# A change to a kernel

A Trainium2 kernel in Tile. Each change is traced through the code before it is run; then its result is given, and at the end why.

## The inputs

From the reference program:

~~~python
D_MODEL = 1024
BATCH = 1
SEQ = 1024
DEPTH = 1
HEAD_DIM = 64
ROPE_THETA = 10000.0
NORM_EPS = 1e-6
NEG_INF = -1e30
FORCE_SCORE = 1e9
DIFF_HEADS = 4
DIFF_VDIM = 2 * HEAD_DIM
DIFF_Q_BLOCK = 128
NSA_HEADS = 8
NSA_KV_GROUPS = 2
NSA_HPG = NSA_HEADS // NSA_KV_GROUPS
CMP_LEN = 32
CMP_STRIDE = 16
CMP_HIDDEN = 4 * HEAD_DIM
SEL_LEN = 64
SEL_TOPK = 16
WINDOW = 512
NSA_Q_BLOCK = 64
D_FF = int(math.ceil(8 * D_MODEL / 3 / 256)) * 256
DIFF_QK = DIFF_HEADS * 2 * HEAD_DIM
DIFF_V = DIFF_HEADS * DIFF_VDIM
NSA_Q = NSA_HEADS * HEAD_DIM
NSA_KV = NSA_KV_GROUPS * HEAD_DIM
NSA_GATES = 3 * NSA_HEADS
MERGE_GATES = 2 * D_MODEL
IN_SPLITS = (DIFF_QK, DIFF_QK, DIFF_V, NSA_Q, NSA_KV, NSA_KV, NSA_KV, NSA_KV, NSA_KV, NSA_KV, NSA_GATES, MERGE_GATES)
IN_DIM = sum(IN_SPLITS)
A_WIDTH = DIFF_V
B_WIDTH = NSA_HEADS * HEAD_DIM
kernel_name = "hybrid_diffattn_nsa_block"
_drawn_inputs = setup_inputs
def setup_inputs(seed: int = 0) -> dict:
    key = jax.random.key(seed)
    ks = jax.random.split(key, 22)
    def nrm(k, shape, scale):
        return jax.random.normal(k, shape, jnp.float32) * scale
    return {
        "x": nrm(ks[0], (BATCH, SEQ, D_MODEL), 1.0),
        "positions": jnp.tile(jnp.arange(SEQ, dtype=jnp.int32)[None, :], (BATCH, 1)),
        "attn_norm_g": 1.0 + nrm(ks[1], (DEPTH, D_MODEL), 0.02),
        "w_in": nrm(ks[2], (DEPTH, D_MODEL, IN_DIM), D_MODEL ** -0.5),
        "diff_lambda": nrm(ks[3], (DEPTH, 4, HEAD_DIM), 0.1),
        "diff_subln_g": 1.0 + nrm(ks[4], (DEPTH, DIFF_VDIM), 0.02),
        "cmp_pe_k": nrm(ks[5], (DEPTH, CMP_LEN, HEAD_DIM), 0.1),
        "cmp_pe_v": nrm(ks[6], (DEPTH, CMP_LEN, HEAD_DIM), 0.1),
        "cmp_k_w1": nrm(ks[7], (DEPTH, CMP_LEN * HEAD_DIM, CMP_HIDDEN), (CMP_LEN * HEAD_DIM) ** -0.5),
        "cmp_k_w2": nrm(ks[8], (DEPTH, CMP_HIDDEN, HEAD_DIM), CMP_HIDDEN ** -0.5),
        "cmp_v_w1": nrm(ks[9], (DEPTH, CMP_LEN * HEAD_DIM, CMP_HIDDEN), (CMP_LEN * HEAD_DIM) ** -0.5),
        "cmp_v_w2": nrm(ks[10], (DEPTH, CMP_HIDDEN, HEAD_DIM), CMP_HIDDEN ** -0.5),
        "w_branch_a": nrm(ks[11], (DEPTH, A_WIDTH, D_MODEL), A_WIDTH ** -0.5),
        "w_branch_b": nrm(ks[12], (DEPTH, B_WIDTH, D_MODEL), B_WIDTH ** -0.5),
        "w_out": nrm(ks[13], (DEPTH, D_MODEL, D_MODEL), D_MODEL ** -0.5),
        "ffn_norm_g": 1.0 + nrm(ks[14], (DEPTH, D_MODEL), 0.02),
        "w_gate": nrm(ks[15], (DEPTH, D_MODEL, D_FF), D_MODEL ** -0.5),
        "w_up": nrm(ks[16], (DEPTH, D_MODEL, D_FF), D_MODEL ** -0.5),
        "w_down": nrm(ks[17], (DEPTH, D_FF, D_MODEL), D_FF ** -0.5),
        "final_norm_g": 1.0 + nrm(ks[18], (D_MODEL,), 0.02),
    }
def setup_inputs(seed=0):
    import zlib
    import numpy as np
    out = dict(_drawn_inputs(seed))
    spreads = {}
    factors = {'attn_norm_g': 3.133,
     'diff_lambda': 8.0,
     'diff_subln_g': 6.299,
     'cmp_pe_k': 8.0,
     'cmp_pe_v': 3.65,
     'cmp_k_w1': 2.866,
     'cmp_k_w2': 2.907,
     'ffn_norm_g': 4.174,
     'final_norm_g': 2.9}
    for name, (base, spread) in spreads.items():
        noise = np.random.default_rng([zlib.crc32(name.encode()), seed]).standard_normal(out[name].shape)
        drawn = base * np.exp(spread * noise) if base else spread * noise
        out[name] = jnp.asarray(drawn.astype(out[name].dtype))
    for name, factor in factors.items():
        out[name] = (out[name] * factor).astype(out[name].dtype)
    return out
~~~

## The kernel

This version passes the check below. Parts that the changes do not touch are left out, as marked.

~~~python
import math
from contextlib import ExitStack
import concourse.bass as bass
import concourse.tile as tile
from concourse import mybir
from concourse._compat import with_exitstack
F32 = mybir.dt.float32
R = mybir.dt.float32r
I32 = mybir.dt.int32
BF = mybir.dt.bfloat16
AF = mybir.ActivationFunctionType
OP = mybir.AluOpType
AX = mybir.AxisListType.X
PSUM = bass.MemoryType.PSUM
S = 1024
OPTB = lambda br, j: False
SCA = lambda br, j: False
JORD = (3, 0, 2, 1)
MGF = lambda n, N: N * ((n + 1) / N) ** 1.0
TK = dict(schedule_with_timeline_sim=True)
D = 1024
NT = S // 128
KD = D // 128
HD = 64
DH = 4
NH = 8
NC = 63
DFF = 2816
NF = DFF // 128
EPS = 1e-6
BIG = 1e30
LAM_INIT = 0.8 - 0.6 * math.exp(-0.3 * 0)
QSCALE = -(HD ** -0.5)
COL_DQ, COL_DK, COL_DV, COL_NQ = 0, 512, 1024, 1536
COL_KC, COL_KS, COL_GATE, COL_MG = 2048, 2304, 2816, 2840
INV_FREQ = [1.0, 0.7498942017555237, 0.5623413324356079, 0.4216965138912201, 0.3162277638912201,
# ... lines 37 to 43 left out
def pieces(value, bits, n):
    out, rest = [], value
    for _ in range(n):
        e = math.floor(math.log2(rest)) - bits + 1
        p = math.floor(rest / 2.0 ** e) * 2.0 ** e
        out.append(p)
        rest -= p
    return out
def bcast_rows(ap, n, extra=()):
    return bass.AP(tensor=ap.tensor, offset=ap.offset, ap=[[0, 128], [1, n]])
@with_exitstack
def hybrid_block(ctx: ExitStack, tc: tile.TileContext, x, positions, attn_norm_g, w_in, diff_lambda,
                 diff_subln_g, cmp_pe_k, cmp_pe_v, cmp_k_w1, cmp_k_w2, cmp_v_w1, cmp_v_w2, w_branch_a,
                 w_branch_b, w_out, ffn_norm_g, w_gate, w_up, w_down, final_norm_g, out):
    nc = tc.nc
    V, A, G, T = nc.vector, nc.scalar, nc.gpsimd, nc.tensor
    x, out = x[0], out[0]
    w_in, w_branch_a, w_branch_b, w_out = w_in[0], w_branch_a[0], w_branch_b[0], w_out[0]
    w_gate, w_up, w_down = w_gate[0], w_up[0], w_down[0]
    mg_dram = [tc.dram_tile((128, S), F32, name="mgd%d" % i) for i in range(2 * KD)]
    ya_dram = [tc.dram_tile((128, S), F32, name="yad%d" % i) for i in range(DH)]
    def pool(name, bufs=1, **kw):
        return tc.tile_pool(name=name, bufs=bufs, reuse_waits="tile", **kw)
    const = ctx.enter_context(pool("const"))
    ident = const.tile([128, 128], F32, name="ident")
    G.memset(ident, 0.0)
    G.affine_select(ident, ident, pattern=[[-1, 128]], compare_op=OP.not_equal, fill=1.0, base=0,
                    channel_multiplier=1)
    causal = const.tile([128, 128], F32, name="causal")
    winmask = const.tile([128, 128], F32, name="winmask")
    G.memset(causal, 0.0)
    G.affine_select(causal, causal, pattern=[[-1, 128]], compare_op=OP.is_ge, fill=BIG, base=0,
                    channel_multiplier=1)
    G.memset(winmask, 0.0)
    G.affine_select(winmask, winmask, pattern=[[1, 128]], compare_op=OP.is_gt, fill=BIG, base=0,
                    channel_multiplier=-1)
    epst = const.tile([128, 1], F32, name="epst")
    V.memset(epst, EPS)
    identb = const.tile([128, 128], BF, name="identb")
    causalb = const.tile([128, 128], BF, name="causalb")
    winb = const.tile([128, 128], BF, name="winb")
    G.tensor_copy(identb, ident)
    G.tensor_copy(causalb, causal)
    G.tensor_copy(winb, winmask)
    def mm3(ps, pairs):
        n = len(pairs)
        for i, ((ah, al), (bh, bl)) in enumerate(pairs):
            T.matmul(ps, ah, bh, start=(i == 0), stop=False)
            T.matmul(ps, ah, bl, start=False, stop=False)
            last = T.matmul(ps, al, bh, start=False, stop=(i == n - 1))
        return last
    def rsqrt(pool, shape, ss, scale, name):
        a = pool.tile(shape, F32, name=name + "_a", bufs=2)
        r = pool.tile(shape, F32, name=name + "_r", bufs=2)
        t = pool.tile(shape, F32, name=name + "_t", bufs=2)
        A.activation(t, ss, AF.Sqrt, scale=scale, bias=epst)
        V.tensor_scalar(a, ss, scale, EPS, op0=OP.mult, op1=OP.add)
# ... lines 101 to 109 left out
    def norm_transpose(pool, psum, ptag, srcs, gain, dst_h, dst_l, tcol, eng=G, ubufs=2, ss=None):
        n = len(srcs)
        known = ss is not None
        if not known:
            ss = pool.tile([128, 2], F32, name="ss", bufs=2)[:, :n]
        sq = pool.tile([128, D], F32, name="sq", bufs=1) if eng is G else None
        us = [pool.tile([128, D], F32, name="u", bufs=ubufs) for _ in srcs]
        for i, src in enumerate(srcs):
            if eng is G:
                G.tensor_mul(us[i], src, gain)
            if not known:
                A.activation(sq if eng is G else us[i], src, AF.Square, accum_out=ss[:, i:i + 1])
        r = rsqrt(pool, [128, n], ss, 1.0 / D, "nrm%d" % n)
        for i, (src, u) in enumerate(zip(srcs, us)):
# ... lines 124 to 126 left out
            else:
                V.scalar_tensor_tensor(u, src, ri, gain, op0=OP.mult, op1=OP.mult)
            tp = psum.tile([128, KD, 128], F32, name=ptag, bufs=2)
            for k in range(KD):
                T.transpose(tp[:, k, :], u[:, k * 128:(k + 1) * 128], ident)
            hs = dst_h[:, :, tcol:tcol + 128]
            A.activation(hs, tp, AF.Copy)
            V.tensor_sub(dst_l[:, :, tcol:tcol + 128], tp, hs)
            tcol += 128
    att = ctx.enter_context(ExitStack())
# ... lines 137 to 140 left out
    uh = ac.tile([128, KD, S], R, name="uh")
    ul = ac.tile([128, KD, S], R, name="ul")
    ropeC = ac.tile([128, NT, 2, HD], F32, name="ropeC")
    ropeS = ac.tile([128, NT, 2, HD], F32, name="ropeS")
    nlam = ac.tile([128, 1], F32, name="nlam")
    gsub = ac.tile([128, 128], F32, name="gsub")
# ... lines 147 to 149 left out
    def tr_tile():
        return psum.tile([128, 4, 128], F32, name="tr", bufs=pcfg["tr"])
    def mm_tile(n):
        t = psum.tile([128, 512], F32, name="mm", bufs=pcfg["mm"])
        return t[:, :n]
    def s_tile():
        return psum.tile([128, 1024], F32, name="s", bufs=2)
    def chunks(w):
        return [(c, min(512, w - c)) for c in range(0, w, 512)]
    def load_weights(wp, parts, cap, rawbufs=1):
        width = sum(n for _, n in parts)
        whs, wls = [], []
        for k0 in range(0, KD, 2):
            if k0 % 4 == 0:
                raw = wp.tile([128, 4, cap], F32, name="pw_raw", bufs=rawbufs)[:, :, :width]
                c = 0
                for c0, n in parts:
                    nc.sync.dma_start(raw[:, :, c:c + n], w_in[k0 * 128:(k0 + 4) * 128, c0:c0 + n].rearrange(
                        "(k p) n -> p k n", p=128))
                    c += n
            rk = raw[:, k0 % 4:k0 % 4 + 2]
            wh = wp.tile([128, 2, cap], R, name="pw_h%d" % k0)[:, :, :width]
            wl = wp.tile([128, 2, cap], R, name="pw_l%d" % k0)[:, :, :width]
            V.tensor_copy(wh, rk)
            V.tensor_sub(wl, rk, wh)
            whs += [wh[:, 0], wh[:, 1]]
            wls += [wl[:, 0], wl[:, 1]]
        return whs, wls
    def project(w, tb, n):
        ps = mm_tile(n)
        ts = slice(tb * 128, (tb + 1) * 128)
        pst_last[0] = mm3(ps, [((uh[:, k, ts], ul[:, k, ts]), (w[0][k], w[1][k])) for k in range(KD)])
        return ps
    def rope_parts(ps, shape, C, Sn):
        n = math.prod(shape)
        v1 = work.tile([128, 256], F32, name="t1")[:, :n]
        v2 = work.tile([128, 256], F32, name="t2")[:, :n]
        if len(shape) == 3:
            v1, v2, pv = [v.rearrange("p (a b c) -> p a b c", a=shape[0], b=shape[1]) for v in (v1, v2, ps)]
        else:
            v1, v2, pv = [v.rearrange("p (a c) -> p a c", a=shape[0]) for v in (v1, v2, ps)]
        V.tensor_mul(v1, pv, C)
        V.tensor_mul(v2[..., 0:32], pv[..., 32:64], Sn[..., 0:32])
        V.tensor_mul(v2[..., 32:64], pv[..., 0:32], Sn[..., 32:64])
        return v1, v2
    def split_pair(dst, src, eng=V):
        hi = dst[..., 0, :]
        eng.tensor_copy(hi.bitcast(R), src)
        eng.tensor_sub(dst[..., 1, :], src, hi)
    def flat(ap):
        return ap.rearrange("p a b -> p (a b)")
    dwx = ExitStack()
    dw = dwx.enter_context(pool("dw"))
    def head_weights(h):
        return load_weights(dw, [(COL_DQ + h * 128, 128), (COL_DK + h * 128, 128), (COL_DV + h * 128, 128)], 384,
                            rawbufs=2)
    with pool("setup", side="right") as sp:
        posi = sp.tile([128, NT], I32, name="posi")
        nc.scalar.dma_start(posi, positions[0].rearrange("(t p) -> p t", p=128))
        xts = [sp.tile([128, D], F32, name="xt", bufs=4)]
        nc.sync.dma_start(xts[0], x[0:128, :])
        gB = sp.tile([128, D], F32, name="gB")
        nc.scalar.dma_start(gB, bcast_rows(attn_norm_g[0], D))
        warm = sp.tile([128, 1], F32, name="warm")
        V.memset(warm, 1.0)
        A.activation(warm, warm, AF.Sqrt)
        inv = sp.tile([128, 32], F32, name="inv")
        for i, f in enumerate(INV_FREQ):
            G.memset(inv[:, i:i + 1], f)
        pos = sp.tile([128, NT], F32, name="pos")
        V.tensor_copy(pos, posi)
        sh = [128, NT, 32]
        ang = sp.tile(sh, F32, name="ang")
        kk = sp.tile(sh, F32, name="kk")
        kb = sp.tile(sh, F32, name="kb")
        magic = 1.5 * 2.0 ** 23
        def cycles(dst, src):
            V.tensor_scalar(dst, src, 1.0 / (2.0 * math.pi), magic, op0=OP.mult, op1=OP.add)
            V.tensor_scalar(dst, dst, magic, None, op0=OP.subtract)
        def rope_angles():
# ... lines 230 to 251 left out
        for tbs in ((0,), (1,), (2, 3), (4, 5), (6, 7)):
            for tb in tbs:
                if tb > 0:
                    xts.append(sp.tile([128, D], F32, name="xt", bufs=4))
                    nc.sync.dma_start(xts[tb], x[tb * 128:(tb + 1) * 128, :])
            if tbs[0] == 1:
                w0 = head_weights(0)
# ... lines 259 to 262 left out
    with pool("da", bufs=2) as da, pool("mgp") as mgp:
        st = {}
        def d_project(n):
            h, i = divmod(n, NT)
            if i == 0:
                st["w"] = w0 if h == 0 else head_weights(h)
                st["kT", h] = da.tile([128, 2, S], R, name="kT")
                st["vv", h] = da.tile([128, NT, 2, 128], R, name="vv")
# ... lines 271 to 274 left out
            t1, t2 = rope_parts(ps[:, :256], (2, 2, HD), ropeC[:, i, :, None, :].to_broadcast(shp),
                                ropeS[:, i, :, None, :].to_broadcast(shp))
            A.activation(vv[:, i, 0], ps[:, 256:384], AF.Copy)
            V.tensor_sub(vv[:, i, 1], ps[:, 256:384], vv[:, i, 0])
            qd = da.tile([128, 2, 2, HD], F32, name="qd")
            for d_ in range(2):
                G.tensor_add(qd[:, :, d_], t1[:, 0], t2[:, 0])
            kf = da.tile([128, 2, HD], F32, name="kf")
            G.tensor_add(kf, t1[:, 1], t2[:, 1])
            ks = da.tile([128, 2, 2, HD], F32, name="ks")
            split_pair(ks, kf, G)
            st["qk", n] = (qd, ks)
        def d_transpose(n):
            h, i = divmod(n, NT)
            qd, ks = st.pop(("qk", n))
            tp = tr_tile()
            for c in range(2):
                T.transpose(tp[:, c], flat(qd[:, c]), ident)
                T.transpose(tp[:, 2 + c], flat(ks[:, c]), ident)
            qh = da.tile([128, 2, 128], R, name="qh")
            ql = da.tile([128, 2, 128], R, name="ql")
            A.activation(qh, tp[:, 0:2], AF.Copy)
            V.tensor_sub(ql, tp[:, 0:2], qh)
            A.activation(st["kT", h][:, :, i * 128:(i + 1) * 128], tp[:, 2:4], AF.Copy)
            st["q", n] = (qh, ql)
        def d_scores(n):
            h, i = divmod(n, NT)
            W = (i + 1) * 128
            qh, ql = st.pop(("q", n))
            kT = st["kT", h]
            mn = da.tile([128, 2], F32, name="mn")
            sm = da.tile([128, 2], F32, name="sm")
            rc = da.tile([128, 2], F32, name="rc")
            p0 = da.tile([128, S], F32, name="p0")[:, :W]
# ... lines 309 to 325 left out
        def d_values(n):
            h, i = divmod(n, NT)
            p0 = st.pop(("p", n))
            if i == 0:
                st["y", h] = (da.tile([128, NT, 128], F32, name="yraw"), da.tile([128, NT], F32, name="yss"))
            yraw, yss = st["y", h]
            o = psum.tile([128, 256], F32, name="o", bufs=1)
            parts = []
            for b0 in range(0, i + 1, 4):
# ... lines 335 to 338 left out
                ah = da.tile([128, 4, 128], R, name="ah")
                al = da.tile([128, 4, 128], R, name="al")
# ... lines 341 to 348 left out
            ot = da.tile([128, 128], F32, name="ot")
# ... lines 350 to 352 left out
        def d_norm(h):
            yraw, yss = st.pop(("y", h))
            rs = rsqrt(da, [128, NT], yss, 1.0 / 128, "sub")
            V.tensor_scalar(rs, rs, 1.0 - LAM_INIT, None, op0=OP.mult)
            for i in range(NT):
                V.scalar_tensor_tensor(yraw[:, i], yraw[:, i], rs[:, i:i + 1], gsub, op0=OP.mult, op1=OP.mult)
            nc.gpsimd.dma_start(ya_dram[h], flat(yraw))
        def lam_scalar():
            lam = da.tile([128, 4, HD], F32, name="lam", bufs=1)
            nc.gpsimd.dma_start(flat(lam), bcast_rows(diff_lambda[0], 4 * HD))
            nc.gpsimd.dma_start(gsub, bcast_rows(diff_subln_g[0], 128))
            lp = da.tile([128, 2, HD], F32, name="lp", bufs=1)
            ls = da.tile([128, 2], F32, name="ls", bufs=1)
            V.tensor_mul(lp, lam[:, 0:4:2, :], lam[:, 1:4:2, :])
            V.tensor_reduce(ls, lp, op=OP.add, axis=AX)
            A.activation(ls, ls, AF.Exp)
            V.tensor_sub(nlam, ls[:, 1:2], ls[:, 0:1])
            V.tensor_scalar(nlam, nlam, -LAM_INIT, None, op0=OP.add)
        def merge_unit(u):
            blk, half = divmod(u, 2)
            if half == 0:
                raw = mgp.tile([128, KD, 128], F32, name="mg_raw")
                wh = mgp.tile([128, KD, 128], R, name="mg_h", bufs=2)
                wl = mgp.tile([128, KD, 128], R, name="mg_l", bufs=2)
                c0 = COL_MG + blk * 128
                nc.sync.dma_start(raw, w_in[:, c0:c0 + 128].rearrange("(k p) n -> p k n", p=128))
                V.tensor_copy(wh, raw)
                V.tensor_sub(wl, raw, wh)
                st["mg"] = (wh, wl)
            wh, wl = st["mg"]
            hs = slice(half * 512, half * 512 + 512)
            with tc.issue_after(st["last"].ins):
                ps = psum.tile([128, 512], F32, name="mg", bufs=1)
                mm3(ps, [((wh[:, k], wl[:, k]), (uh[:, k, hs], ul[:, k, hs])) for k in range(KD)])
            mst = mgp.tile([128, 512], F32, name="mg_st", bufs=2)
            A.activation(mst, ps, AF.Copy)
            nc.gpsimd.dma_start(mg_dram[blk][:, hs], mst)
        N = DH * NT
        mg_done = [0]
        def mg_target(n):
            return int(MGF(n, N) + 1e-6)
        for n in range(-2, N):
# ... lines 395 to 404 left out
            if n >= 0:
                while mg_done[0] < mg_target(n):
                    merge_unit(mg_done[0])
                    mg_done[0] += 1
                if n >= NT and n % NT == 0:
                    d_norm(n // NT - 1)
        d_norm(DH - 1)
    dwx.close()
    pst.close()
# ... lines 414 to 417 left out
    gates = nks.tile([128, NT, 24], F32, name="gates")
    kC = nks.tile([128, 2, 2, HD], R, name="kC")
    vC = nks.tile([128, 2, 2, 128], R, name="vC")
    cmask = nks.tile([128, NT, HD], BF, name="cmask")
    nka = att.enter_context(pool("nka", side="right"))
    kNs, vNs = [], []
    def kv_tiles(pl, j):
        vNs.append(pl.tile([128, NT, 2, 2, HD], R, name="vN%d" % j))
        kNs.append(pl.tile([128, 2, 2, S], R, name="kN%d" % j))
# ... lines 427 to 432 left out
    pe = cp.tile([128, 2, 2, HD], F32, name="pe")
    for j, src in enumerate((cmp_pe_k, cmp_pe_v)):
        for var in range(2):
            nc.gpsimd.dma_start(pe[:, j, var, :], bass.AP(
                tensor=src.tensor, offset=src.offset + var * 16 * HD, ap=[[0, 8], [HD, 16], [1, HD]]))
    cm32 = cp.tile([128, NT, HD], F32, name="cm32")
    G.memset(cm32, 0.0)
    G.affine_select(cm32, cm32, pattern=[[128, NT], [-16, HD]], compare_op=OP.is_ge, fill=BIG, base=-31,
                    channel_multiplier=1)
    G.tensor_copy(cmask, cm32)
    xC = cp.tile([128, 2, 2, 2, 2, S // 2], R, name="xC")
    def pipelined(first, second, items, lag=1):
        buf = []
        for it in items:
            buf.append((it, first(it)))
            if len(buf) > lag:
                second(*buf.pop(0))
        for b in buf:
            second(*b)
    kst = {}
    def k_project(it):
# ... lines 454 to 458 left out
        ps = project(kst["w"], tb, 280 if kind == "c" else 256)
        sh = [128, 2, HD]
        if kind == "q":
# ... lines 462 to 464 left out
            qf = work2.tile([128, 4, HD], F32, name="xf")
            G.tensor_add(qf, t1, t2)
            qs = work2.tile([128, 4, 2, HD], F32, name="xs", bufs=4)
# ... lines 468 to 472 left out
        if kind == "kv":
            kd = work2.tile([128, 2, 2, HD], F32, name="xc")
            for d_ in range(2):
                G.tensor_add(kd[:, :, d_], t1, t2)
            vN = vNs[j]
            A.activation(vN[:, tb, :, 0], pv, AF.Copy)
            V.tensor_sub(vN[:, tb, :, 1], pv, vN[:, tb, :, 0])
            return kd
        A.activation(gates[:, tb], ps[:, 256:280], AF.Copy)
        xc = work2.tile([128, 2, 2, HD], F32, name="xc")
        G.tensor_add(xc[:, 0], t1, t2)
        A.activation(xc[:, 1], pv, AF.Copy)
        out_ = []
        for jj in range(2):
            xs = work2.tile([128, 2, 2, 2, HD], F32, name="xs", bufs=4)
# ... lines 488 to 494 left out
    def k_transpose(it, data):
        kind, j, tb = it
        ts = slice(tb * 128, (tb + 1) * 128)
        if kind == "q":
            tp = tr_tile()
            for b in range(4):
                T.transpose(tp[:, b], flat(data[:, b]), ident)
            A.activation(qN[:, j * 4:j * 4 + 4, ts], tp, AF.Copy)
        elif kind == "kv":
            tp = tr_tile()
            for g in range(2):
                T.transpose(tp[:, g], flat(data[:, g]), ident)
            kN = kNs[j]
            A.activation(kN[:, 0, :, ts], tp[:, 0:2], AF.Copy)
            V.tensor_sub(kN[:, 1, :, ts], tp[:, 0:2], kN[:, 0, :, ts])
        else:
            for jj in range(2):
                tp = tr_tile()
                for g in range(2):
                    for var in range(2):
                        T.transpose(tp[:, g * 2 + var], flat(data[jj][:, g, var]), ident)
                hs_ = slice(tb * 64, tb * 64 + 64)
                for par in range(2):
                    rows = slice(par * 64, par * 64 + 64)
                    hi = xC[rows, 0, jj, :, :, hs_].rearrange("p v g t -> p g v t")
                    src = tp[rows, :, par::2].rearrange("p (g v) t -> p g v t", g=2)
                    A.activation(hi, src, AF.Copy)
                    V.tensor_sub(xC[rows, 1, jj, :, :, hs_].rearrange("p v g t -> p g v t"), src, hi)
    pipelined(k_project, k_transpose, [("c", 0, tb) for tb in range(NT)] + [("kv", 0, tb) for tb in range(NT)])
    for j, (w1, w2) in enumerate(((cmp_k_w1, cmp_k_w2), (cmp_v_w1, cmp_v_w2))):
        hc = mm_tile(256)[:127]
        w1v = w1[0].rearrange("(m p) n -> p m n", p=128)
        w2s = cp.tile([128, 2, 2, HD], F32, name="w2s")
        for r in range(2):
            nc.gpsimd.dma_start(w2s[:, :, r], w2[0].rearrange("(f p) n -> p f n", p=128))
        for mc in range(0, 16, 4):
            raw = cp.tile([128, 4, 256], F32, name="w1_raw", bufs=2)
            wh = cp.tile([128, 4, 256], R, name="w1_h", bufs=2)
            wl = cp.tile([128, 4, 256], R, name="w1_l", bufs=2)
            nc.sync.dma_start(raw, w1v[:, mc:mc + 4, :])
            A.activation(wh, raw, AF.Copy)
            V.tensor_sub(wl, raw, wh)
            for b in range(4):
                m = mc + b
                sv = [flat(xC[:, v, j, m // 8])[:, m % 8 + (m // 8) * 8:m % 8 + (m // 8) * 8 + 8 * 126 + 1:8]
                      for v in range(2)]
                T.matmul(hc, sv[0], wh[:, b], start=(m == 0), stop=False)
                T.matmul(hc, sv[0], wl[:, b], start=False, stop=False)
                T.matmul(hc, sv[1], wh[:, b], start=False, stop=(m == 15))
        hs = cp.tile([128, 256], F32, name="hs")
        A.activation(hs[:127], hc, AF.Silu)
        hT = cp.tile([128, 2, 128], F32, name="hT")
        tp = tr_tile()
        for f in range(2):
            T.transpose(tp[:, f, :127], hs[:127, f * 128:(f + 1) * 128], ident[:127, :127])
        V.memset(hT, 0.0)
        V.tensor_copy(hT[:, :, 0:63], tp[:, 0:2, 0:63])
        V.tensor_copy(hT[:, :, 64:127], tp[:, 0:2, 64:127])
        if j == 0:
            kp = mm_tile(128)
            for f in range(2):
                T.matmul(kp, flat(w2s[:, f]), hT[:, f], start=(f == 0), stop=(f == 1))
            kp = kp.rearrange("p (a b) -> p a b", a=2)
            V.tensor_copy(kC[:, 0], kp)
            V.tensor_sub(kC[:, 1], kp, kC[:, 0])
        else:
            V.memset(vC.bitcast(F32), 0.0)
            hd = cp.tile([128, 2, 2, HD], F32, name="hd")
            for g in range(2):
# ... lines 564 to 566 left out
                for f in range(2):
                    T.matmul(vp, flat(hd[:, f]), w2s[:, f, 0], start=(f == 0), stop=(f == 1))
                for par in range(2):
                    rows = slice(par * 64, par * 64 + 64)
                    V.tensor_copy(vC[rows, g, par, 0:64], vp[rows])
                    V.tensor_sub(vC[rows, g, par, 64:128], vp[rows], vC[rows, g, par, 0:64])
# ... lines 573 to 575 left out
    qN = nkb.tile([128, NH, S], R, name="qN")
# ... lines 577 to 584 left out
    ybT = ybp.enter_context(pool("yb")).tile([128, NH // 2, S], F32, name="ybT")
    yap = ybp.enter_context(pool("ya"))
    ya = [yap.tile([128, DH, S], R, name="ya%d" % i) for i in range(2)]
    def ya_transpose(h):
        yr = yap.tile([128, NT, 128], F32, name="yr")
        nc.sync.dma_start(flat(yr), ya_dram[h])
        for i0 in (0, 4):
            tp = tr_tile()
            for b in range(4):
                T.transpose(tp[:, b], yr[:, i0 + b], ident)
            dst = [y[:, h, i0 * 128:i0 * 128 + 512] for y in ya]
            A.activation(dst[0], flat(tp), AF.Copy)
            V.tensor_sub(dst[1], flat(tp), dst[0])
    with pool("na", bufs=2) as na:
        nst = {}
        sh8 = [128, NH, HD]
        def n_cmp(j):
            for a in range(2):
                i = 2 * j + a
                ts = slice(i * 128, (i + 1) * 128)
                cs = s_tile()[:, :512]
                T.matmul(cs, identb, cmask[:, i:i + 1, :].to_broadcast(sh8), start=True, stop=False)
                for h in range(NH):
                    for v in range(2):
                        T.matmul(cs[:, h * 64:h * 64 + 64], qN[:, h, ts], kC[:, v, h // 4], start=False,
                                 stop=(h == NH - 1 and v == 1))
                cs = cs.rearrange("p (a b) -> p a b", a=NH)
                pc = na.tile(sh8, F32, name="pc", bufs=8)
                cst = na.tile([128, NH], F32, name="cst")
                V.tensor_reduce(cst, cs, op=OP.min, axis=AX)
                V.tensor_sub(pc, cs, cst[:, :, None].to_broadcast(sh8))
                A.activation(pc, pc, AF.Exp, scale=-1.0)
                V.tensor_reduce(cst, pc, op=OP.add, axis=AX)
                V.reciprocal(cst, cst)
                V.tensor_mul(cst, cst, gates[:, i, 0:8])
                if i == 0:
                    G.affine_select(cst, cst, pattern=[[0, NH]], compare_op=OP.is_ge, fill=0.0, base=-31,
                                    channel_multiplier=1)
                G.tensor_mul(pc, pc, cst[:, :, None].to_broadcast(sh8))
                nst["pc", j, a] = pc
        def n_scores(u):
            j, h, br = u
            g = h // 4
            pb = []
            sm = na.tile([128, 2], F32, name="sm", bufs=4)
            for a in range(2):
                i = 2 * j + a
                k0 = 0 if br == 0 else max(0, i - 4)
                W = (i + 1 - k0) * 128
                s_ = s_tile()
                qv = qN[:, h, i * 128:(i + 1) * 128]
                for c0, n in chunks(W):
                    for v in range(2):
                        if v == 1:
                            if c0 + n == W:
                                T.matmul(s_[:, W - 128:W], identb, causalb, start=False, stop=False)
                            if c0 == 0 and br == 1 and i >= 4:
                                T.matmul(s_[:, 0:128], identb, winb, start=False, stop=False)
                        T.matmul(s_[:, c0:c0 + n], qv, kNs[br][:, v, g, k0 * 128 + c0:k0 * 128 + c0 + n],
                                 start=(v == 0), stop=(v == 1))
                mn = na.tile([128, 1], F32, name="mn", bufs=4)
                V.tensor_reduce(mn, s_[:, :W], op=OP.min, axis=AX)
                p = na.tile([128, S if br == 0 else 640], F32, name="p%d" % br, bufs=3)[:, :W]
                A.activation(p, s_[:, :W], AF.Exp, bias=mn, scale=-1.0, accum_out=sm[:, a:a + 1])
                pb.append((p, k0))
            V.reciprocal(sm, sm)
            V.tensor_mul(sm, sm, gates[:, 2 * j:2 * j + 2, (br + 1) * 8 + h])
            for a in range(2):
                p = pb[a][0]
                if SCA(br, j):
                    A.activation(p, p, AF.Copy, scale=sm[:, a:a + 1])
                else:
                    G.tensor_mul(p, p, sm[:, a:a + 1].to_broadcast([128, p.shape[1]]))
            nst["p", u] = pb
        def n_values(u):
            j, h, br = u
            g = h // 4
            i0, i1 = 2 * j, 2 * j + 1
            pb = nst.pop(("p", u))
            if br == 0:
                total = 2 * (1 + (i1 + 1) + (i1 - max(0, i0 - 4) + 1))
                nst["o"] = [mm_tile(256), 0, total]
                if h % 2 == 0:
                    tp = tr_tile()
                    for a in range(2):
                        T.transpose(tp[:, a], flat(nst["pc", j, a][:, h:h + 2]), ident)
                    ch = na.tile([128, 2, 128], R, name="ch")
                    cl = na.tile([128, 2, 128], R, name="cl")
                    A.activation(ch, tp[:, 0:2], AF.Copy)
                    V.tensor_sub(cl, tp[:, 0:2], ch)
                    nst["c"] = (ch, cl)
            ost = nst["o"]
            def av(lhsT, rhs, q0, q1):
                o, done, total = ost
                T.matmul(o[:, q0:q1], lhsT, rhs, start=(done == 0), stop=(done == total - 1))
                ost[1] += 1
            def flush():
                if "todo" in nst:
                    nst.pop("todo")()
            def after_cmp(h=h, g=g, c=nst["c"]):
                for t in c:
                    av(vC[:, g, h % 2], flat(t), 0, 256)
            for b0 in range(pb[0][1], i1 + 1, 4):
                nb = min(4, i1 + 1 - b0)
                ph = na.tile([128, 4, 2, 128], R, name="ph", bufs=2)
                pl = na.tile([128, 4, 2, 128], R, name="pl", bufs=2)
                for a, i in enumerate((i0, i1)):
                    p, k0 = pb[a]
                    bs = [b for b in range(b0, b0 + nb) if k0 <= b <= i]
                    if not bs:
                        continue
                    tp = tr_tile()
                    for b in bs:
                        T.transpose(tp[:, b - b0], p[:, (b - k0) * 128:(b - k0 + 1) * 128], ident)
                    sl = slice(bs[0] - b0, bs[-1] - b0 + 1)
                    if OPTB(br, j):
                        pf = na.tile([128, 4, 128], F32, name="pf", bufs=3)
                        A.activation(pf[:, sl], tp[:, sl], AF.Copy)
                        V.tensor_copy(ph[:, sl, a], pf[:, sl])
                        G.tensor_sub(pl[:, sl, a], pf[:, sl], ph[:, sl, a])
                    else:
                        A.activation(ph[:, sl, a], tp[:, sl], AF.Copy)
                        V.tensor_sub(pl[:, sl, a], tp[:, sl], ph[:, sl, a])
                flush()
                if br == 0 and b0 == 0:
                    after_cmp()
                def go(b0=b0, nb=nb, ph=ph, pl=pl):
                    for b in range(b0, b0 + nb):
                        q0 = 0 if b <= i0 else 128
                        q1 = 256 if b >= pb[1][1] else 128
                        for pt in (ph, pl):
                            av(flat(vNs[br][:, b, g]), flat(pt[:, b - b0])[:, q0:q1], q0, q1)
                nst["todo"] = go
            if br == 1:
                def fin(o=ost[0], go=nst["todo"]):
                    go()
                    assert ost[1] == ost[2]
                    r0 = (h % 2) * 64
                    ot = na.tile([64, 256], F32, name="ot")
                    A.activation(ot, o[64:128], AF.Copy)
                    V.tensor_add(ybT[r0:r0 + 64, h // 2, i0 * 128:i0 * 128 + 256], o[0:64], ot)
                nst["todo"] = fin
        blocks = [(hp, j) for hp in range(NH // 2) for j in JORD]
        units = [(j, 2 * hp + e, br) for hp, j in blocks for e in range(2) for br in range(2)]
        n_cmp(JORD[0])
        n_scores(units[0])
        for n, u in enumerate(units):
            if n + 1 < len(units):
                n_scores(units[n + 1])
            n_values(u)
            blk, r = divmod(n, 4)
            if r == 1 and blk + 1 < len(JORD):
                nst.pop("todo")()
                n_cmp(JORD[blk + 1])
            if r == 1 and blk in (5, 7, 9, 11):
                ya_transpose((blk - 5) // 2)
        if "todo" in nst:
            nst.pop("todo")()
    att.close()
    mres = ctx.enter_context(ExitStack())
    mT = mres.enter_context(pool("mT", side="right")).tile([128, 2, KD, S], R, name="mT")
    wop = mres.enter_context(pool("wo", side="right"))
    NW = 256
    def load_wo(ch):
        whs, wls = [], []
        for k0 in range(0, KD, 2):
            if k0 % 4 == 0:
                raw = wop.tile([128, 4, NW], F32, name="wo_raw")
                nc.sync.dma_start(raw, w_out[k0 * 128:(k0 + 4) * 128, ch * NW:(ch + 1) * NW].rearrange(
                    "(k p) n -> p k n", p=128))
            rk = raw[:, k0 % 4:k0 % 4 + 2]
            wh = wop.tile([128, 2, NW], R, name="wo_h%d" % k0)
            wl = wop.tile([128, 2, NW], R, name="wo_l%d" % k0)
            V.tensor_copy(wh, rk)
            V.tensor_sub(wl, rk, wh)
            whs += [wh[:, 0], wh[:, 1]]
            wls += [wl[:, 0], wl[:, 1]]
        return whs, wls
    def load_ffn_weights(pl, nm, src, f, bufs):
        raw = pl.tile([128, KD, 128], F32, name=nm + "r", bufs=1)
        nc.sync.dma_start(raw, src[:, f * 128:(f + 1) * 128].rearrange("(k p) n -> p k n", p=128))
        wh = pl.tile([128, KD, 128], R, name=nm + "h", bufs=bufs)
        wl = pl.tile([128, KD, 128], R, name=nm + "l", bufs=bufs)
        V.tensor_copy(wh, raw)
        V.tensor_sub(wl, raw, wh)
        return wh, wl
    with pool("br") as br, pool("brp", space=PSUM) as bp:
        yb = [br.tile([128, NH // 2, S], R, name="yb%d" % i) for i in range(2)]
        for hp in range(NH // 2):
            V.tensor_copy(yb[0][:, hp], ybT[:, hp])
            V.tensor_sub(yb[1][:, hp], ybT[:, hp], yb[0][:, hp])
        for dm in range(KD):
            ws = []
            for nm, src in (("wa", w_branch_a), ("wb", w_branch_b)):
                raw = br.tile([128, 4, 128], F32, name=nm + "_r", bufs=1)
                nc.sync.dma_start(raw, src[:, dm * 128:(dm + 1) * 128].rearrange("(k p) n -> p k n", p=128))
                wh = br.tile([128, 4, 128], R, name=nm + "_h", bufs=2)
                wl = br.tile([128, 4, 128], R, name=nm + "_l", bufs=2)
                V.tensor_copy(wh, raw)
                V.tensor_sub(wl, raw, wh)
                ws.append((wh, wl))
            sg = br.tile([128, 2, S], F32, name="sg", bufs=2)
            for b in range(2):
                nc.sync.dma_start(sg[:, b], mg_dram[b * KD + dm])
            A.activation(sg, sg, AF.Sigmoid)
            for half in range(2):
                hs = slice(half * 512, half * 512 + 512)
                for b, yy in enumerate((ya, yb)):
                    ps = bp.tile([128, 512], F32, name="br", bufs=4)
                    mm3(ps, [((ws[b][0][:, k], ws[b][1][:, k]), (yy[0][:, k, hs], yy[1][:, k, hs]))
                             for k in range(4)])
                    V.tensor_mul(sg[:, b, hs], sg[:, b, hs], ps)
                V.tensor_add(sg[:, 0, hs], sg[:, 0, hs], sg[:, 1, hs])
                V.tensor_copy(mT[:, 0, dm, hs], sg[:, 0, hs])
                V.tensor_sub(mT[:, 1, dm, hs], sg[:, 0, hs], mT[:, 0, dm, hs])
        wo = load_wo(0)
    ybp.close()
    hres = ctx.enter_context(pool("hres"))
    hx = hres.tile([128, NT, D], F32, name="hx")
    u2 = hres.tile([128, 2, KD, S], R, name="u2")
    ff0 = ctx.enter_context(pool("ff0"))
    wg0 = load_ffn_weights(ff0, "w0", w_gate, 0, 1)
    with pool("op") as op, pool("opp", space=PSUM) as pp:
        gF = op.tile([128, D], F32, name="gF")
        nc.sync.dma_start(gF, bcast_rows(ffn_norm_g[0], D))
        for tb in range(NT):
            nc.sync.dma_start(hx[:, tb], x[tb * 128:(tb + 1) * 128, :])
        junk = op.tile([128, NW], F32, name="junk")
        ssp = op.tile([128, NT, D // NW], F32, name="ssp")
        sst = op.tile([128, NT], F32, name="sst")
        for ch in range(D // NW):
            if ch > 0:
                wo = load_wo(ch)
            for tb in range(NT):
                ts = slice(tb * 128, (tb + 1) * 128)
                ps = pp.tile([128, 512], F32, name="wo", bufs=4)[:, :NW]
                mm3(ps, [((mT[:, 0, k, ts], mT[:, 1, k, ts]), (wo[0][k], wo[1][k])) for k in range(KD)])
                hsl = hx[:, tb, ch * NW:(ch + 1) * NW]
                V.tensor_add(hsl, hsl, ps)
# ... lines 824 to 829 left out
    with pool("ff") as ff, pool("ffp", space=PSUM) as fp:
        gO = ff.tile([128, D], F32, name="gO")
        nc.sync.dma_start(gO, bcast_rows(final_norm_g, D))
        def gate_up(f):
            cs = slice(f * 128, (f + 1) * 128)
            ws = []
            ws.append(wg0 if f == 0 else load_ffn_weights(ff, "wg", w_gate, f, 2))
            ws.append(load_ffn_weights(ff, "wu", w_up, f, 2))
            raw = ff.tile([128, D], F32, name="wdr", bufs=1)
            nc.sync.dma_start(raw, w_down[cs, :])
            dh = ff.tile([128, D], R, name="wdh", bufs=2)
            dl = ff.tile([128, D], R, name="wdl", bufs=2)
            V.tensor_copy(dh, raw)
            V.tensor_sub(dl, raw, dh)
            hh = ff.tile([128, S], R, name="hh", bufs=2)
            hl = ff.tile([128, S], R, name="hl", bufs=2)
            for half in range(2):
                hs = slice(half * 512, half * 512 + 512)
                pgu = []
                for b in range(2):
                    ps = fp.tile([128, 512], F32, name="gu%d" % b, bufs=2)
                    wh, wl = ws[b]
                    mm3(ps, [((wh[:, k], wl[:, k]), (u2[:, 0, k, hs], u2[:, 1, k, hs])) for k in range(KD)])
                    pgu.append(ps)
                sl = ff.tile([128, 512], F32, name="sl", bufs=2)
                A.activation(sl, pgu[0], AF.Silu)
                V.tensor_mul(sl, sl, pgu[1])
                V.tensor_copy(hh[:, hs], sl)
                V.tensor_sub(hl[:, hs], sl, hh[:, hs])
            return hh, hl, dh, dl
        def down(sts, last):
            for tb in range(NT):
                ts = slice(tb * 128, (tb + 1) * 128)
                for c in range(2):
                    cs = slice(c * 512, c * 512 + 512)
                    ps = fp.tile([128, 512], F32, name="dn", bufs=4)
                    mm3(ps, [((hh[:, ts], hl[:, ts]), (dh[:, cs], dl[:, cs])) for hh, hl, dh, dl in sts])
                    V.tensor_add(hx[:, tb, cs], hx[:, tb, cs], ps)
                if last:
                    sq = ff.tile([128, D], F32, name="sq", bufs=1)
                    y = ff.tile([128, D], F32, name="y", bufs=2)
                    ss = ff.tile([128, 1], F32, name="ss", bufs=2)
                    A.activation(sq, hx[:, tb], AF.Square, accum_out=ss)
                    r = rsqrt(ff, [128, 1], ss, 1.0 / D, "fin")
                    if tb in (0, 2, 4):
                        G.tensor_mul(y, hx[:, tb], gO)
                        A.activation(y, y, AF.Copy, scale=r)
                    else:
                        V.scalar_tensor_tensor(y, hx[:, tb], r, gO, op0=OP.mult, op1=OP.mult)
                    nc.sync.dma_start(out[ts, :], y)
        sts = []
        for f in range(NF):
# ... lines 882 to 885 left out
_INS = ["x", "positions", "attn_norm_g", "w_in", "diff_lambda", "diff_subln_g", "cmp_pe_k", "cmp_pe_v",
        "cmp_k_w1", "cmp_k_w2", "cmp_v_w1", "cmp_v_w2", "w_branch_a", "w_branch_b", "w_out", "ffn_norm_g",
        "w_gate", "w_up", "w_down", "final_norm_g"]
def kernel(**inputs):
# ... lines 890 to 894 left out
    for name in _INS:
        a = np.ascontiguousarray(inputs[name])
        arrays[f"in_{name}_dram"] = a
        args.append(nc.dram_tensor(f"in_{name}_dram", a.shape, mybir.dt.from_np(a.dtype),
                                   kind="ExternalInput").ap())
    args.append(nc.dram_tensor("out_0_dram", (1, S, D), F32, kind="ExternalOutput").ap())
# ... lines 901 to 905 left out
~~~

## The check

Each version is built for the chip and then run in the instruction-level simulator with its race detector on. The run must end, and the outputs must be finite and agree with the reference within bounds. A version can fail by a data race, a semaphore race, a deadlock, NaN or inf, wrong values, a read of memory that it has not written, or a refusal by the build. The simulator fills memory that was never written with NaN and refuses most reads of bytes that still belong to an earlier tile. Tile gives a tile its slot at its first write; tiles of one tag take their slots in the order in which the code first writes them, while other ready work may be reordered; a deadlock over slots is found when the kernel is built. The race detector takes semaphore waits and drains, with what follows from them, as order. Queue order serves between TensorE's matmuls and transposes, except in the row-tile case below; on another engine it does not order a compute instruction's write after an earlier compute instruction's read, whatever the distance. It also counts as data races, when nothing orders them, two engines on one PSUM bank and 32-partition quadrant, reads included; two matmuls from different row tiles of one tiling mode into one bank and quadrant; and two Pool instructions in which different Q7 cores both read or both write the same 16 partitions, the cores being counted from each operand's start partition. A wait on an engine's compute instruction covers its earlier compute instructions. Most reads of SBUF or PSUM bytes last written under another tensor's name are refused, padding included.

## Change 1, to the kernel above

~~~diff
--- before.py
+++ after.py
@@ -61,6 +61,7 @@
     w_in, w_branch_a, w_branch_b, w_out = w_in[0], w_branch_a[0], w_branch_b[0], w_out[0]
     w_gate, w_up, w_down = w_gate[0], w_up[0], w_down[0]
     mg_dram = [tc.dram_tile((128, S), F32, name="mgd%d" % i) for i in range(2 * KD)]
+    ba_dram = [tc.dram_tile((128, S), F32, name="bad%d" % i) for i in range(KD)]
     ya_dram = [tc.dram_tile((128, S), F32, name="yad%d" % i) for i in range(DH)]
     def pool(name, bufs=1, **kw):
         return tc.tile_pool(name=name, bufs=bufs, reuse_waits="tile", **kw)
@@ -596,6 +597,23 @@
             A.activation(dst[0], flat(tp), AF.Copy)
             V.tensor_sub(dst[1], flat(tp), dst[0])
     with pool("na", bufs=2) as na:
+        def branch_a(u):
+            dm, half = divmod(u, 2)
+            if half == 0:
+                raw = na.tile([128, DH, 128], F32, name="wa_r", bufs=1)
+                wh = na.tile([128, DH, 128], R, name="wa_h", bufs=2)
+                wl = na.tile([128, DH, 128], R, name="wa_l", bufs=2)
+                nc.sync.dma_start(raw, w_branch_a[:, dm * 128:(dm + 1) * 128].rearrange("(k p) n -> p k n", p=128))
+                V.tensor_copy(wh, raw)
+                V.tensor_sub(wl, raw, wh)
+                nst["wa"] = (wh, wl)
+            wh, wl = nst["wa"]
+            hs = slice(half * 512, half * 512 + 512)
+            ps = flat(tr_tile())
+            mm3(ps, [((wh[:, k], wl[:, k]), (ya[0][:, k, hs], ya[1][:, k, hs])) for k in range(DH)])
+            bst = na.tile([128, 512], F32, name="ba_st", bufs=1)
+            A.activation(bst, ps, AF.Copy)
+            nc.gpsimd.dma_start(ba_dram[dm][:, hs], bst)
         nst = {}
         sh8 = [128, NH, HD]
         def n_cmp(j):
@@ -609,7 +627,7 @@
                         T.matmul(cs[:, h * 64:h * 64 + 64], qN[:, h, ts], kC[:, v, h // 4], start=False,
                                  stop=(h == NH - 1 and v == 1))
                 cs = cs.rearrange("p (a b) -> p a b", a=NH)
-                pc = na.tile(sh8, F32, name="pc", bufs=8)
+                pc = na.tile(sh8, F32, name="pc", bufs=2)
                 cst = na.tile([128, NH], F32, name="cst")
                 V.tensor_reduce(cst, cs, op=OP.min, axis=AX)
                 V.tensor_sub(pc, cs, cst[:, :, None].to_broadcast(sh8))
@@ -724,20 +742,24 @@
                     A.activation(ot, o[64:128], AF.Copy)
                     V.tensor_add(ybT[r0:r0 + 64, h // 2, i0 * 128:i0 * 128 + 256], o[0:64], ot)
                 nst["todo"] = fin
-        blocks = [(hp, j) for hp in range(NH // 2) for j in JORD]
+        blocks = [(hp, j) for j in range(NT // 2) for hp in range(NH // 2)]
         units = [(j, 2 * hp + e, br) for hp, j in blocks for e in range(2) for br in range(2)]
-        n_cmp(JORD[0])
+        n_cmp(0)
         n_scores(units[0])
         for n, u in enumerate(units):
             if n + 1 < len(units):
                 n_scores(units[n + 1])
             n_values(u)
             blk, r = divmod(n, 4)
-            if r == 1 and blk + 1 < len(JORD):
+            if r == 1 and blk % 4 == 3 and blk < 12:
                 nst.pop("todo")()
-                n_cmp(JORD[blk + 1])
-            if r == 1 and blk in (5, 7, 9, 11):
-                ya_transpose((blk - 5) // 2)
+                n_cmp(blk // 4 + 1)
+            if n < 4:
+                ya_transpose(n)
+            if r == 3 and blk >= 1:
+                branch_a(blk - 1)
+                if blk == 15:
+                    branch_a(15)
         if "todo" in nst:
             nst.pop("todo")()
     att.close()
@@ -775,7 +797,7 @@
             V.tensor_sub(yb[1][:, hp], ybT[:, hp], yb[0][:, hp])
         for dm in range(KD):
             ws = []
-            for nm, src in (("wa", w_branch_a), ("wb", w_branch_b)):
+            for nm, src in (("wb", w_branch_b),):
                 raw = br.tile([128, 4, 128], F32, name=nm + "_r", bufs=1)
                 nc.sync.dma_start(raw, src[:, dm * 128:(dm + 1) * 128].rearrange("(k p) n -> p k n", p=128))
                 wh = br.tile([128, 4, 128], R, name=nm + "_h", bufs=2)
@@ -786,12 +808,15 @@
             sg = br.tile([128, 2, S], F32, name="sg", bufs=2)
             for b in range(2):
                 nc.sync.dma_start(sg[:, b], mg_dram[b * KD + dm])
+            bat = br.tile([128, S], F32, name="bat", bufs=2)
+            nc.sync.dma_start(bat, ba_dram[dm])
             A.activation(sg, sg, AF.Sigmoid)
+            G.tensor_mul(sg[:, 0], sg[:, 0], bat)
             for half in range(2):
                 hs = slice(half * 512, half * 512 + 512)
-                for b, yy in enumerate((ya, yb)):
+                for b, yy in ((1, yb),):
                     ps = bp.tile([128, 512], F32, name="br", bufs=4)
-                    mm3(ps, [((ws[b][0][:, k], ws[b][1][:, k]), (yy[0][:, k, hs], yy[1][:, k, hs]))
+                    mm3(ps, [((ws[0][0][:, k], ws[0][1][:, k]), (yy[0][:, k, hs], yy[1][:, k, hs]))
                              for k in range(4)])
                     V.tensor_mul(sg[:, b, hs], sg[:, b, hs], ps)
                 V.tensor_add(sg[:, 0, hs], sg[:, 0, hs], sg[:, 1, hs])
~~~

### Trace

1. The diff, hunk by hunk.
 - Adds eight DRAM tiles `bad0..7`, [128, 1024] F32.
 - Adds `branch_a(u)`: tags `wa_r` (1 buffer), `wa_h` and `wa_l` (2 each), `ba_st` (1) in pool `na`. It takes one `tr` PSUM tile, issues 12 matmuls, a ScalarE copy and a Pool-queue DMA.
 - `pc` goes from 8 buffers to 2.
 - Blocks run with j outer and hp inner. `n_cmp` runs once per j, `ya_transpose(n)` at n = 0..3, and `branch_a` at r == 3.
 - Branch phase: the `wa` weights go. `bat` (2 buffers) is loaded from `ba_dram`, Pool multiplies it into `sg[:, 0]`, and the matmul loop keeps only b = 1.

2. Do two `pc` slots suffice? `n_cmp(0)` writes pc for a = 0 and a = 1, filling both. The readers are the transposes under `if br == 0:` and `if h % 2 == 0:`, which is r = 0 of each block. For j = 0 those are n = 0, 4, 8, 12, with h = 0, 2, 4, 6. `n_cmp(1)` is called at blk = 3, r = 1, so n = 13, after `n_values` of n = 12 has issued the last reads. Later calls come at n = 29 (j = 2, last read n = 28) and n = 45 (j = 3, last read n = 44). `blk < 12` stops a call at blk 15. Every key (j, a) exists before its first use: j = 1 starts at n = 16.

3. Could that slot wait become a cycle? `V.tensor_sub(pc, cs, ...)` for j = 1 waits for the n = 12 transposes. Those need `tr` slots, not the `s` slot that `cs` holds, and `tr` slots are freed by evacuations that need no new `pc`. `n_scores(units[14])` is issued before `n_cmp(1)` and its `s` tiles are freed by the exp of the same unit. No instruction waits on a later one here.

4. The `todo` handling. At n = 13 the unit has br = 1, so `nst["todo"] = fin` has just been set. `nst.pop("todo")()` therefore finds it, and `assert ost[1] == ost[2]` meets the full count. At n = 14 `flush` tests `"todo" in nst` and skips. The accumulation's first matmul stays `after_cmp`, over columns 0..256, because it follows `flush()` and precedes any `go` of that unit. For j = 0 total is 2(1 + 2 + 2) = 10: 2 from cmp, 4 from br 0, 4 from br 1.

5. Does the new order cover all outputs? The 16 pairs (hp, j) each occur once, giving 64 units. `ybT` is written at rows r0, column hp, range i0*128..+256 for each pair and both e, so all of it is written.

6. Is `ya` ready for `branch_a`? `ya_transpose(0..3)` are issued at n = 0, 1, 2, 3, and each writes `y[:, h, 0:1024]` for both `ya` tiles in two halves. The first `branch_a` is at blk = 1, r = 3, n = 7. It reads `ya[0][:, k, hs]` for k = 0..3, all issued earlier and tracked. `yr` has one slot, so head 1's DMA waits for head 0's eight transposes; these do not depend on head 1. `ya_dram[h]` was written by `d_norm`, the last being `d_norm(DH - 1)`, well before.

7. `branch_a` trips. u = blk − 1 gives 0..14 for blk 1..15, then `branch_a(15)` at blk 15. u = 0 has dm 0, half 0, and loads weights; u = 1 reuses `nst["wa"]`. u = 7 is dm 3, half 1. u = 14 loads dm 7 and u = 15 uses it. So each `ba_dram[dm]` gets both 512-column halves. `nst` is bound after the `def` but before any call.

8. Operands. `flat(tr_tile())` is 4*128 = 512 fp32, one 2 KiB bank, fitting the Trainium skill's PSUM page limit of one bank per matmul output. `mm3` opens with start on the first of 12 matmuls into a bank of its own, so no other group's bits are cleared. `wh` and `ya` are both R with K = 128. ScalarE evacuates it; the Pool DMA reads SBUF `bst`, not PSUM. TensorE against ScalarE on the bank is ordered by tile dependencies.

9. Slots of the new tags. `wa_h` and `wa_l` rotate every two calls; dm + 2 waits for dm's matmuls, long issued. `wa_r` waits for the two VectorE reads. `ba_st` waits for the preceding DMA, which needs only that earlier copy. A pending `fin` holds an `mm` tile and `ph`/`pl`, never a `tr` slot, so `branch_a` cannot starve behind it. The value of `pcfg["tr"]` is left out, but `branch_a` holds one slot at a time.

10. Space in `na`: `pc` is 8*64*4 = 2048 bytes, and six fewer buffers free 12288. New: `wa_r` 2048, `wa_h` 4096, `wa_l` 4096, `ba_st` 2048, total 12288. The net change is exactly zero. In `br`: removed 2048 + 4096 + 4096 = 10240, added `bat` 2*4096 = 8192, a saving of 2048.

11. Branch phase values. Originally `sg0 = sigmoid(mg0) * psA` and `sg1 = sigmoid(mg1) * psB`, then a sum. Now Pool forms `sg[:, 0] * bat`, with `bat` = psA of that dm over 1024 columns. VectorE forms `sg[:, 1, hs] * ps`, and the add is kept. `ws` has one element, `wb`, and `ws[0]` names it, so the index is right. `sg` still loads both mg blocks.

12. Races in that phase. Sigmoid (ScalarE), the multiply (Pool) and the add (VectorE) touch `sg`; each pair crosses engines and is tracked by Tile. Pool operands are all SBUF and start at partition 0, so core partitions agree. The in-place output equals its input elementwise. The `bat` load reads `ba_dram[dm]`, written by Pool-queue DMAs. The Trainium skill's DMA page says queues give no order, only completion semaphores; `ba_dram` is a `tc.dram_tile`, so the same tile tracking sets that wait. Both halves are written under that name before the read.

13. Pool closures. `bst` lives in `na`, which closes before `br` opens; its last DMA is an accessor of the tile, so reuse of its bytes waits on it. `ya` outlives its last reader, since `ybp.close()` comes after the branch phase. Left-out parts of `k_project`, `rsqrt` and the setup lie outside the moved accesses.

14. Weighing: no fault was met. The riskiest new access is the two-slot reuse of `pc`, closed by `if r == 1 and blk % 4 == 3 and blk < 12`, which puts `n_cmp` after the last transposes. Next is the `bat` read, closed by the extra `branch_a(15)`. The forecast is a pass, with residual risk in slots or capacity in unprinted lines.

Verdict before the run: it passes the check (chance of passing: 90 in 100).

### Result

The version passed the check.

## Why change 1 passed

A near version read memory that it had not written, or went out of bounds:

~~~text
RuntimeError: Attempt to read data for sbuf tensor ya0_6887 (id: 943) accessed memory that's potentially conflicting with
  - uh_117 (line 142, id: 13)
~~~

From that version to this one:

~~~diff
--- before.py
+++ after.py
@@ -755,8 +755,10 @@
                 nst.pop("todo")()
                 n_cmp(blk // 4 + 1)
-            if n < 8 and n % 2 == 1:
-                ya_transpose(n // 2)
-            if r == 3:
-                branch_a(blk)
+            if n < 4:
+                ya_transpose(n)
+            if r == 3 and blk >= 1:
+                branch_a(blk - 1)
+                if blk == 15:
+                    branch_a(15)
         if "todo" in nst:
             nst.pop("todo")()
~~~

The easiest break was the order of filling and reading `ya`. `branch_a` reads `ya[0][:, k, hs]` and `ya[1][:, k, hs]` for all four k, so all four `ya_transpose` calls must stand before its first call in the code. Tile orders a read after writes already traced; a write traced later does not come before it.

Here `if n < 4:` with `ya_transpose(n)` fills heads 0 to 3 at n = 0 to 3. `if r == 3 and blk >= 1:` first calls `branch_a(0)` at n = 7.

In the near version `ya_transpose(n // 2)` ran at n = 1, 3, 5, 7, while `branch_a(blk)` first ran at blk 0, r 3, which is n = 3. Only heads 0 and 1 were written then; heads 2 and 3 came at n = 5 and 7. The message fits: `ya0` was read where the bytes still belonged to `uh`. Heads 2 and 3 are the likely place, since the message prints no columns.

Either edit alone puts all four transposes ahead of `branch_a(0)`: the new transposes finish at n = 3 before the call in the same trip, and the delayed call comes at n = 7 after the old `ya_transpose(3)` (neither alone run). The shift loses no unit: `branch_a(blk - 1)` gives 0 to 14 and `branch_a(15)` adds the last.

The rule comes from the check's statement and the message.

On a chip. No chip run of this version is shown, and a pass in the simulator leaves that open.

The trace in hindsight. The forecast was right. Step 6 decided it: it set the four `ya_transpose` calls at n = 0 to 3 against the first `branch_a` at n = 7. Step 7 counted all sixteen units. The recounts agree: 12288 bytes freed and added in `na`, 2048 saved in `br`, and last `pc` reads at n = 12, 28, 44 before the calls at n = 13, 29, 45.

No step in it fails. Step 14 put `pc` reuse first, whereas the near version broke at the `ya` read, which step 6 had closed. Step 13 set the left-out parts aside without their lines, and step 9 rested on an unprinted `pcfg["tr"]`; the pass settles the build's slot and space doubts for this version in the simulator.

To carry over. When a consumer of a whole tile is moved into the loop that fills the tile piece by piece, find the trip of the last fill and of the first read, and check that every fill it needs stands earlier in the code.
